# A change to a kernel

A Trainium2 kernel in raw Bass. Each change is traced through the code before it is run; then its result is given, and at the end why.

## The inputs

From the reference program:

~~~python
D_MODEL = 2048
BATCH = 1
SEQ = 256
DEPTH = 2
GRID_W = 64
CTX_LEN = 256
HEAD_DIM = 128
N_GROUPS = 4
GROUP_HEADS = D_MODEL // (N_GROUPS * HEAD_DIM)
GROUP_WIDTH = GROUP_HEADS * HEAD_DIM
MIX_WIDTH = N_GROUPS * GROUP_WIDTH
KV_HEADS = 2
KV_WIDTH = KV_HEADS * HEAD_DIM
DIFF_DIM = HEAD_DIM // 2
WINDOW = 128
Q_BLOCK = 128
NA_WIN_H = 8
NA_WIN_W = 16
NA_COL_BLOCK = 16
NA_KEY_COLS = NA_COL_BLOCK + NA_WIN_W
ROPE_THETA = 10000.0
EPS = 1e-6
NEG_INF = -1e30
IN_SIZES = (GROUP_WIDTH, GROUP_WIDTH, GROUP_WIDTH,
            GROUP_WIDTH, KV_WIDTH, KV_WIDTH,
            GROUP_WIDTH, GROUP_WIDTH, GROUP_WIDTH,
            GROUP_WIDTH, KV_WIDTH, KV_WIDTH,
            MIX_WIDTH)
IN_WIDTH = sum(IN_SIZES)
DEPTH_2 = 1
CHUNK = 64
N_META = 16
D_SSM = D_MODEL // 2
SSM_GROUP = 16
N_SSM_GROUPS = D_SSM // SSM_GROUP
SSM_STATE = 64
DT_MIN = 1e-3
DT_MAX = 1e-1
MLA_HEADS = 8
QK_NOPE = 128
QK_ROPE = 64
V_HEAD = 128
Q_LORA = 512
KV_LORA = 256
ROPE_BASE = 10000.0
def setup_inputs(seed=0):
    out = dict(first_inputs(seed))
    for name, value in second_inputs(seed + 1).items():
        if name != "x":
            out[name + "_2"] = value
    return out
def setup_inputs(seed=0):
    import zlib
    import numpy as np
    out = dict(_drawn_inputs(seed))
    spreads = {}
    factors = {'win_sink': 8.0,
     'qk_q_norm_g': 8.0,
     'qk_k_norm_g': 6.682,
     'lam_re_2': 162.552,
     'lam_im_2': 23.048,
     'log_dt_2': 21.616,
     'b_re_2': 8.0,
     'b_im_2': 8.0,
     'c_re_2': 8.0,
     'c_im_2': 8.0}
    for name, (base, spread) in spreads.items():
        noise = np.random.default_rng([zlib.crc32(name.encode()), seed]).standard_normal(out[name].shape)
        drawn = base * np.exp(spread * noise) if base else spread * noise
        out[name] = __import__('jax').numpy.asarray(drawn.astype(out[name].dtype))
    for name, factor in factors.items():
        out[name] = (out[name] * factor).astype(out[name].dtype)
    return out
~~~

## The kernel

This version passes the check below. Parts that the changes do not touch are left out, as marked.

~~~python
import math
import numpy as np
import concourse.bass as bass
from concourse import mybir
F32 = mybir.dt.float32
F32R = mybir.dt.float32r
ALU = mybir.AluOpType
ACT = mybir.ActivationFunctionType
AX = mybir.AxisListType
P = 128
D = 2048
KT = D // P
DEPTH = 2
LAT, CTX = 256, 256
NT = (LAT + CTX) // P
LT = LAT // P
GRID = 64
HD = 128
HEADS = 4
SUB = 64
CH = 512
# ... lines 22 to 24 left out
MASKED = -1e30
# ... lines 26 to 28 left out
KP = PIECE // CH
# ... lines 30 to 36 left out
META = 16
T2 = META + LAT
Q0 = META - 2
TQ = T2 - Q0
DS = 1024
ST = DS // P
SJ = 32
MH = 8
QL, KL = 512, 256
# ... lines 46 to 52 left out
    at = 0
# ... lines 54 to 64 left out
    at = 0
    for name, n in entries:
        CONST[name] = (at, at + n)
        at += n
    return at
NCONST = _constants(("ident", P), ("ones", P), ("minus_half", 1))
NCONST1 = _constants(("cos_h", LT * SUB), ("sin_h", LT * SUB), ("cos_s", LT * 32), ("sin_s", LT * 32),
                     ("win_mask", LT * LAT))
# ... lines 73 to 79 stand in the diff
ROPE = {"diff": "sub", "win": "head", "na": None, "qk": "head"}
MOD_FIRST = 2 * MODC // 3
MOD_PIECES = MOD_FIRST * KT // KP
MOD_SLOTS = 8
MOD_ORDER = (0, 4, 1, 5, 2, 6, 3, 7)
def weight_plan(A):
    plan = [A["w_in"][0, c, g] for first in range(0, KT // KP, 2) for c in IN_ORDER[:2] for g in (first, first + 1)]
    for l in range(DEPTH):
        for c in IN_ORDER[0 if l else 1:]:
# ... lines 89 to 100 stand in the diff
    for f in range(FT):
        plan.extend(A["w_up"][half * FT + f, g] for half in range(2) for g in range(2))
    for c in range(4):
        plan.extend(A["w_down"][c, g] for g in range(FT // KP))
        plan.append(A["w_down_end"][c])
    return plan
START = (None, 0)
class Events:
    def __init__(self):
        self.when, self.counted = {}, False
    def at(self, *event):
        if not self.counted or event == (None,):
            return START
        return self.when[event]
# ... lines 115 to 125 left out
class Bank:
# ... lines 127 to 130 left out
    def claim(self, *use):
        if use not in self.earlier:
            self.earlier[use], self.now = self.now, use
        before = self.earlier[use]
        return START if before is None else self.events.at("free", *before)
# ... lines 136 to 140 left out
class Seen:
    def __init__(self):
        self.value = {}
    def new(self, *points):
        for sem, n in points:
            if n and n > self.value.get(sem.name, 0):
                self.value[sem.name] = n
                yield sem, n
# ... lines 149 to 151 left out
    def __init__(self, t, words, at=0):
        self.t, self.words, self.at = t, words, at
    def one(self, words):
        at = self.at
# ... lines 156 to 165 left out
class Order:
# ... lines 167 to 171 left out
        self.turned, self.side_work, self.background, self.feature_work, self.delayed = [], [], [], [], []
        self.clock, self.credit, self.pace = 0, 0.0, 1.0
        self.acc, self.acc_banks, self.on_scalar = 3, 4, False
        self.projections, self.row, self.scratch, self.unit, self.pb = 0, 0, 0, 0, 0
        self.turn = [0, 1]
# ... lines 177 to 183 left out
    def do(self, *step):
        self.steps.append(step)
# ... lines 186 to 199 left out
    def take(self):
        n = self.taken
        self.taken += 1
        self.finish_split()
        while self.split < min(self.pieces, n + HALVES) and self.split < self.loaded:
            self.do("high", self.split)
            self.low_todo.append(self.split)
            self.split += 1
            if self.split <= n + 1:
                self.finish_split()
        if n not in self.split_have:
            self.finish_split()
        return n
    def advance(self, works):
        try:
            next(works[0])
        except StopIteration:
            works.pop(0)
# ... lines 218 to 228 left out
    def side(self, work=1.0):
        self.clock += 1
        while self.delayed and self.delayed[0][0] <= self.clock:
            self.late()
        if self.turned:
            if self.turned[0][0] < self.clock:
                self.do(*self.turned.pop(0)[1])
        elif self.side_work:
            self.credit += self.pace * work
            while self.side_work and self.credit >= 1.0:
                self.credit -= 1.0
                self.advance(self.side_work)
        if self.tables_beside and self.tables and self.clock % TABLE_EVERY == 0:
            self.advance(self.tables)
        if self.background and self.clock % (8 if self.side_work else 3) == 0:
            self.advance(self.background)
        self.finish_split()
# ... lines 246 to 249 left out
    def next_acc(self):
        self.acc = (self.acc + 1) % self.acc_banks
        return self.acc
    def rows(self):
# ... lines 254 to 257 left out
    def turns(self, which):
# ... lines 259 to 288 left out
        for _ in range(MOD_SLOTS):
# ... lines 290 to 347 left out
    def modulation(self):
# ... lines 349 to 354 left out
        i, row, held = 0, -1, None
        for l, q, blocks in rounds:
            if q != held:
                row, held = row + 1, q
# ... lines 359 to 365 left out
            for j in blocks:
                first = q == (3 if l and j < 2 * KT else 0)
# ... lines 368 to 388 left out
    def stream_end(self, l, stream):
        tiles = range(stream * LT, stream * LT + LT)
        for step, at in (("row_scale", l), ("new_h", l), ("scale_rows", l + 1), ("rows_scaled", l + 1)):
# ... lines 392 to 399 left out
        for _ in range(CONTEXT_AFTER):
# ... lines 401 to 450 left out
    def attention(self, l, g, kind, kvh, tiles):
        units = [(t, h) for t in tiles for h in range(HEADS)]
        first = self.unit
# ... lines 454 to 511 left out
    def layer(self, l):
        tiles = tuple(range(NT))
        qtiles = tiles if l < DEPTH - 1 else tiles[:LT]
        for place, g in enumerate(PLACES):
            kind, kvh, parts = GROUPS[g]
# ... lines 517 to 619 left out
    def columns(self, use, bank, pieces, x, x0, t0, t1):
        for g in range(pieces):
            m = self.take()
            self.do("columns", use, bank, m, 0, KT // 2, 8 * g, 8 * pieces - 1, x, x0, t0, t1, True)
            self.side(2.9)
    def gained(self, name, f):
        self.do("gain_high", name, f)
        self.gained_end()
        self.to_gain.append(("gain_low", name, f))
    def gained_end(self):
        while self.to_gain:
            self.do(*self.to_gain.pop())
    def sum_squares(self, name, f, n, bank):
        self.do("square_sum", name, f, n, bank, self.squares.get(f % 2))
        self.squares[f % 2] = ("squares_added", name, f)
    def row_mean(self, name, n, bank):
        self.do("row_mean", name, n, bank, self.rb_before)
        self.rb_before = ("norm_turned", name)
# ... lines 638 to 640 left out
    def second_block(self):
        self.acc_banks = 3
        self.u_ready, self.in2_done = 0, False
        self.squares, self.rb_before, self.to_gain = {}, None, []
        self.side_work, self.credit = [], 0.0
        for f in range(KT):
            self.do("h_turn", f, 3 + f % 5, self.copies())
            self.gained("mix", f)
        self.gained_end()
# ... lines 650 to 659 stand in the diff
                self.do("b_part", 0)
            if i == 1:
                self.row_turn("mix")
                self.do("row_spread", "mix")
                self.do("b_part", 1)
                self.do("c_blocks")
            if i == 2:
                for m in range(2):
                    for at in range(0, ST, 4):
                        self.do("b_turn", m, at, 3 + (2 * m + at // 4) % 2, self.copies())
                self.side_work.append(self.scan())
                self.pace = SCAN_PACE
            if i >= 2:
                while held:
# ... lines 674 to 740 stand in the diff
        self.do("half_b")
        for ct in range(ST):
            bank = self.next_acc()
            self.columns(("glu", ct), bank, 1, "g", 0, 0, TQ)
            if ct > 1:
                self.sum_squares("ssm", ct - 2, ST, 7)
            self.do("glu", ct, bank)
            self.gained("ssm", ct)
# ... lines 749 to 754 stand in the diff
            bank = self.next_acc()
            self.columns(("out2", name, ct), bank, 1, name, ST, 0, TQ)
            held.append(("add_h", name, ct, bank))
            if name == "ssm" and ct > 3:
                self.sum_squares("ffn", ct - 4, KT, 7)
            if summed < ST:
                for f in range(summed, min(summed + 4, ST)):
                    self.sum_squares(name, f, ST, sums)
                summed = min(summed + 4, ST)
# ... lines 764 to 784 left out
        self.acc_banks = 4
# ... lines 786 to 809 left out
def build(nc, A, out):
    def semaphore(name):
        return nc.semaphore(name).__enter__()
    def tensor(name, words, dtype=F32):
        held = nc.sbuf_tensor(name, [P, words], dtype)
        return held, held.__enter__()
    events = Events()
    at = events.at
    signals = []
    def signal(name):
        signals.append(Signal(events, semaphore(name)))
        return signals[-1]
    def loading(name):
        signals.append(Signal(events, semaphore(name), 16))
        return signals[-1]
    banks = [Bank(events, nc.psum_tensor(f"bank{i}", [P, CH], F32).__enter__()) for i in range(8)]
    small_words = 208
    common_words = RAW * PIECE + NCONST + NVEC + 2 * 3 * KT * 2 + 2 * KT * 2 + small_words + 4 * SJ
    _, common_t = tensor("common", common_words + KT * T2)
    _, split_t = tensor("split_weights", 2 * HALVES * PIECE, F32R)
# ... lines 830 to 921 left out
    q_nope = q_nope_words.rearrange("p (h t) -> p h t", t=TQ)
# ... lines 923 to 935 left out
    mpt = [late_words[:, 2 * T2:2 * T2 + 3 * P].rearrange("p (a b) -> p a b", b=P),
# ... lines 937 to 940 left out
    mla_cols = [small.one(4) for _ in range(4)]
# ... lines 942 to 949 left out
    mla_p = mp + tmp2
# ... lines 951 to 956 left out
    _, act_r = tensor("gated_split", 2 * FT * LAT, F32R)
    act_s = act_r[:, :].rearrange("p (s f t) -> p s f t", s=2, f=FT)
    ffn_words = 6 * LAT + 4 * TQ + LT * D
    _, ffn_t = tensor("ffn_work", ffn_words)
# ... lines 961 to 968 left out
    _, end_t = tensor("final_work", D + CH)
    fin_g, square_out = end_t[:, 0:D], end_t[:, D:D + CH]
    ssf, rsf = small.one(LT * 4), small.one(LT)
    def in2_into(ct):
        if ct < ST:
            return u_t[:, ct, :], ("u_ready", ct)
        if ct < ST + QL // P:
            return qa_t[:, ct - ST, :], ("qa_ready", ct - ST)
        if ct < ST + (QL + KL) // P:
            return kva_t[:, ct - ST - QL // P, :], ("kva_ready", ct - ST - QL // P)
        return pe_tmps[0], ("pe_in", "k")
    norms = dict(
        mix=(h_t, KT, D, "mix_g", x_s, 0, 0, T2, "h_ready"), qa=(qa_t, QL // P, QL, "qa_g", qa_s, 0, 0, T2, "qa_ready"),
        kva=(kva_t, KL // P, KL, "kva_g", kva_s, 0, 0, T2, "kva_ready"),
        attn=(q_nope, ST, DS, "attn_g", x_s, ST, 0, TQ, "o_ready"), ssm=(u_t, ST, DS, "ssm_g", x_s, ST, Q0, T2, "ya_ready"),
# ... lines 984 to 995 stand in the diff
    def layer_free(l, last=NT - 1):
        return (at("scaled", l, last), at("kept")) if l else (at("mod_used", MOD_PIECES - 1),)
    def part_free(l, g, part):
        place = PLACES.index(g)
        if part == "q" and place % 2:
            return (hid_free(l) if place == 1 else at("valued", order.group_ends[(l, 1)]),)
        if place == 0:
# ... lines 1003 to 1026 left out
    def tensor_program(e):
        seen = Seen()
# ... lines 1029 to 1100 left out
        def scores_diff(u, l, g, t, h, pb):
            k0 = 0 if t < LT else LAT
            for s_ in range(2):
                sb, part = banks[4 + s_], slice(s_ * SUB, (s_ + 1) * SUB)
# ... lines 1105 to 1109 left out
        def scores(u, l, g, kind, kvh, t, h, pb):
            k0 = 0 if t < LT else LAT
            sb = banks[4 + u % 2]
# ... lines 1113 to 1124 left out
        def values(u, l, g, kvh, t, h):
            ob, k0, hk = banks[7], 0 if t < LT else LT, h // (HEADS // kvh)
# ... lines 1127 to 1147 left out
        def h_turn(f, bank, on_scalar):
# ... lines 1149 to 1154 left out
            done.then_inc(*stream_turned.tick(("h_turned", f)))
        def row_turn(name, cols_before):
# ... lines 1157 to 1161 left out
            for j, x0 in enumerate(range(0, w, P)):
                x1 = min(x0 + P, w)
# ... lines 1164 to 1176 left out
        def b_turn(m, i0, bank, on_scalar):
# ... lines 1178 to 1183 left out
            done.then_inc(*ssm_turned.tick(("b_turned", m, i0)))
        def columns(use, bank, m, w0, kt, k0, last, x, x0, t0, t1, ends):
            hi, lo = split_piece(m)
            acc, src = banks[bank], moving[x]
            ready = ("g_split",) if x == "g" else ("normed", x)
            for s, n in seen.new(at("lo", m), acc.claim("columns", *use)):
                e.wait_ge(s, n)
            for k in range(kt):
                kk, words = k0 + k, slice(w0 + k * P, w0 + (k + 1) * P)
                for s, n in seen.new(at(*ready, kk)):
                    e.wait_ge(s, n)
                done = triple(acc[:, 0:t1 - t0], (hi[:, words], lo[:, words]),
                              (src[:, 0, x0 + kk, t0:t1], src[:, 1, x0 + kk, t0:t1]), kk == 0, kk == last)
            names = [("used", m)] * ends + [("columns", *use)] * (k0 + kt - 1 == last)
            if names:
                done.then_inc(*products_done.tick(*names))
        def scan_feed(j):
            rows, i = slice(32 * (j % 4), 32 * (j % 4) + 32), j // 4
            for m in range(2):
# ... lines 1203 to 1206 left out
                e.matmul(bank[:, 0:T2], bt[m][rows, i, :], u_t[rows, i, :], start=True, stop=True).then_inc(
                    *scan_fed.tick(("scan_fed", m, j)))
        def scan_read(j):
            rows, bank = slice(32 * (j % 4), 32 * (j % 4) + 32), banks[7]
# ... lines 1211 to 1213 left out
            e.matmul(bank[rows, 0:T2], c_im[:, j, :], scan_h[:, 1, :], start=False, stop=True,
                     tile_position=(0, rows.start)).then_inc(*scan_summed.tick(("scan_y", j)))
# ... lines 1216 to 1221 left out
        def turn_pe(which, bank):
# ... lines 1223 to 1227 left out
        def v_products(c, n_, bank, m):
            hi, lo = split_piece(m)
            for s, n in seen.new(at("lo", m), at("normed", "kva", 0), at("normed", "kva", 1), at("padded"),
                                 banks[bank].claim("v", c, n_)):
                e.wait_ge(s, n)
            for k in range(2):
                words = slice(k * CH, (k + 1) * CH)
                done = triple(banks[bank][:, :], tuple(kva_s[:, s, k, n_ * P:(n_ + 1) * P] for s in range(2)),
                              (hi[:, words], lo[:, words]), k == 0, k == 1)
# ... lines 1237 to 1243 stand in the diff
            e.matmul(sb[0:rows, 0:keys], q_nope[:, h, a:a + rows], k_nope[:, h, 0:keys], start=True, stop=False)
            e.matmul(sb[0:rows, 0:keys], q_pe[hp, h // 2, a:a + rows], k_pe[hp, 0:keys], start=False, stop=True).then_inc(
# ... lines 1246 to 1252 stand in the diff
                x1 = min(x0 + P, keys)
                done = e.transpose(tb[0:x1 - x0, j * P:j * P + rows], mla_p[x % 4][0:rows, x0:x1], ident[0:rows, 0:rows])
# ... lines 1255 to 1262 stand in the diff
                done = e.matmul(ob[:, a:a + rows], v_rows[j][0:x1 - x0, h * HD:(h + 1) * HD], mpt[x % 2][0:x1 - x0, j, 0:rows],
                                start=j == 0, stop=j == len(starts) - 1)
            done.then_inc(*mla_valued.tick(("mla_valued", x)))
        def ffn_begin():
            for s, n in seen.new(at("h2_ready", KT - 1), at("row_kept", "ffn")):
                e.wait_ge(s, n)
        def h_rows_turn(t, c, bank, on_scalar):
            tb = banks[bank]
# ... lines 1271 to 1286 left out
        tasks = dict(begin=begin, mod_products=mod_products, mod_turn=mod_turn, x_turn=x_turn, normed_turn=normed_turn,
# ... lines 1288 to 1291 left out
                     mla_values=mla_values, ffn_begin=ffn_begin, h_rows=h_rows_turn, down=down)
# ... lines 1293 to 1297 left out
    features_made, heads_made, maxima_done, probs_combined, outputs_made, stream_made = (
# ... lines 1299 to 1302 left out
    def vector_program(e):
        seen = Seen()
# ... lines 1305 to 1322 left out
        def scale_rows(l, t):
# ... lines 1324 to 1326 left out
            e.tensor_scalar(r, r, 1.0 / D, EPS, ALU.mult, ALU.add).then_inc(*features_made.tick(("row_mean", l, t)))
# ... lines 1328 to 1332 left out
        def ssm_parameters():
# ... lines 1334 to 1350 left out
            e.tensor_scalar(k["ph"], k["ph"], 1.0 / (2.0 * math.pi), None, ALU.mult).then_inc(*ssm_made.tick())
# ... lines 1352 to 1438 left out
        def mod_scale(l, i):
            tiles = slice(0, KT) if l else slice(4 * i, 4 * i + 4)
            first, last = (0, KT) if l else (4 * i, 4 * i + 4)
# ... lines 1442 to 1444 left out
            e.tensor_scalar(scaled_g[l][:, tiles, :], mod_all[l][:, KT + first:KT + last, :], 1.0, None, ALU.add).then_inc(
                *modulation_scaled.tick())
            e.wait_ge(*modulation_scaled.last())
            e.tensor_tensor(scaled_g[l][:, tiles, :], scaled_g[l][:, tiles, :],
                            bc(vecs[:, g0 + first:g0 + last], 2, (P, width, 2)), ALU.mult).then_inc(
# ... lines 1450 to 1505 left out
            e.tensor_reduce(hs, h3((turn_a, turn_b)[x % 2][:, 0:w]), AX.X, ALU.add).then_inc(*heads_made.tick(("turn", x)))
# ... lines 1507 to 1521 left out
        def rotate_heads(l, nh, rope, p, t, bank, r, x, z):
            half = (SUB if rope == "sub" else HD) // 2
# ... lines 1524 to 1567 left out
        def scores(u, l, g, kind, kvh, t, h, pb):
            n_, m, sb, scale = NT * P - (0 if t < LT else LAT), mx[u % 4], banks[4 + u % 2], HD ** -0.5
# ... lines 1570 to 1604 left out
        def heads_out(u, l, g, kind, t, r):
            ob, dst, tile = banks[7], hid[:, t, g * CH:(g + 1) * CH], u // HEADS
# ... lines 1607 to 1630 left out
        def heads_scaled(u, l, g, t, r):
# ... lines 1632 to 1640 left out
            e.scalar_tensor_tensor(out=h3(o), in0=h3(o), scalar=(0.8 - 0.6 * math.exp(-0.3 * l)) - 1.0,
                                   in1=bc(subln, 1, (P, HEADS, HD)), op0=ALU.mult, op1=ALU.mult).then_inc(
# ... lines 1643 to 1694 left out
        def b_part(m):
            crb, cib = bc(ssm_cr, 2, (P, SJ, 16)), bc(ssm_ci, 2, (P, SJ, 16))
            x1, x2, op = ((raw_bre, raw_bim, ALU.subtract), (raw_bim, raw_bre, ALU.add))[m]
            for s, n in seen.new(at("ssm_in"), at("coefficients", "ci"), at("zeroed"), ssm_made.last()):
                e.wait_ge(s, n)
            e.tensor_tensor(j3(bar_a), j3(x1), crb, ALU.mult).then_inc(*ssm_made.tick())
            e.tensor_tensor(j3(bar_b), j3(x2), cib, ALU.mult).then_inc(*ssm_made.tick())
            e.wait_ge(*ssm_made.last())
            for s_ in range(2):
                half = slice(s_ * SUB, (s_ + 1) * SUB)
                e.tensor_tensor(blocks[half, m, :, s_, :], j3(bar_a[half]), j3(bar_b[half]), op).then_inc(
                    *ssm_made.tick(*[("b_blocks",)] * (m * s_)))
        def h_mean():
            for j, (x0, x1) in enumerate(row_blocks):
# ... lines 1709 to 1711 left out
                e.tensor_scalar(c, c, 1.0 / D, EPS, ALU.mult, ALU.add).then_inc(*norms_made.tick(("norm_mean", "mix", j)))
# ... lines 1713 to 1719 left out
        def row_mean(name, n_, bank, rb_before):
            w, width = norms[name][7] - norms[name][6], norms[name][2]
            for s, n in seen.new(at("squares_added", name, n_ - 1), point(rb_before)):
                e.wait_ge(s, n)
            e.tensor_scalar(rb2[:, 0:w], banks[bank][:, 0:w], 1.0 / width, norm_eps.get(name, EPS), ALU.mult, ALU.add).then_inc(
                *norms_made.tick(("norm_row", name), ("free", "sum", name)))
        def row_turn(name, cols_before):
# ... lines 1727 to 1732 left out
            for j, x0 in enumerate(starts):
                x1 = min(x0 + P, w)
                names = [("free", "norm", name)] * (j == len(starts) - 1)
                e.tensor_copy(norm_cols[0:x1 - x0, j:j + 1], tb[0:x1 - x0, j * P:j * P + 1]).then_inc(
# ... lines 1737 to 1762 left out
        def c_blocks():
            for s, n in seen.new(at("c_zeroed"), at("ssm_in")):
                e.wait_ge(s, n)
            for s_ in range(2):
                half = slice(s_ * SUB, (s_ + 1) * SUB)
                names = [("c_ready",)] * s_
                e.tensor_copy(c_re[half, :, s_ * 16:s_ * 16 + 16], j3(raw_cre[half])).then_inc(*ssm_made.tick())
                e.tensor_scalar(c_im[half, :, s_ * 16:s_ * 16 + 16], j3(raw_cim[half]), -1.0, None, ALU.mult).then_inc(
# ... lines 1771 to 1818 left out
        def in2_out(ct, bank):
# ... lines 1820 to 1824 left out
        def turn_pe(which, bank):
            src, dst, t0 = (pe_tmps[0], k_pe, 0) if which == "k" else (pe_tmps[(which + 1) % 3][:, 0:TQ], q_pe[:, which, :], Q0)
            t = turn_tmp[:, 0:T2 - t0]
            for s, n in seen.new(at("consts_2"), at("pe_in", which), at(*h_turned)):
                e.wait_ge(s, n)
            e.tensor_tensor(dst, src, cut(consts2, "pe_cos")[:, t0:T2], ALU.mult).then_inc(*block_made.tick())
            for s, n in seen.new(at("pe_turned", which), at("pe_ready", which - 1 if which else "k") if which != "k" else START):
                e.wait_ge(s, n)
            e.tensor_tensor(t, banks[bank][:, 0:T2 - t0], cut(consts2, "pe_sin")[:, t0:T2], ALU.mult).then_inc(
                *block_made.tick(("free", "turn_pe", which)))
            e.wait_ge(*block_made.last())
# ... lines 1836 to 1842 stand in the diff
                for s, n in seen.new(at("normed", "kva", KL // P - 1), at("normed", "qa", QL // P - 1)):
                    e.wait_ge(s, n)
            if rows == P:
                e.scalar_tensor_tensor(out=pr, in0=sb[:, 0:keys], scalar=mscale, in1=cut(consts2, "mla_mask")[:, n_ * T2:n_ * T2 + keys],
                                       op0=ALU.mult, op1=ALU.add).then_inc(*mla_masked.tick(("free", "mla", x)))
            else:
                e.tensor_scalar(pr, sb[0:rows, 0:keys], mscale, None, ALU.mult).then_inc(*mla_masked.tick(("free", "mla", x)))
# ... lines 1850 to 1852 left out
            e.tensor_reduce(mm[:, 0:1], pr, AX.X, ALU.max).then_inc(*mla_masked.tick())
            e.wait_ge(*mla_masked.last())
            e.tensor_scalar(mm[:, 0:1], mm[:, 0:1], -1.0, None, ALU.mult).then_inc(*mla_masked.tick(("mla_maximum", x)))
        def mla_scale(x):
            mm = mla_cols[x % 4][0:mla_tiles[x % 3][1]]
            for s, n in seen.new(at("mla_exp", x)):
                e.wait_ge(s, n)
            e.reciprocal(mm[:, 2:3], mm[:, 1:2]).then_inc(*mla_masked.tick(("mla_inverse", x)))
        def add_h(name, ct, bank):
# ... lines 1862 to 1866 left out
            e.tensor_tensor(t, banks[bank][:, 0:TQ], kept_rows[name][:, 0:TQ], ALU.mult).then_inc(
                *block_made.tick(("free", "columns", "out2", name, ct)))
            e.wait_ge(*block_made.last())
            e.tensor_tensor(h_t[:, ct, Q0:T2], h_t[:, ct, Q0:T2], t, ALU.add).then_inc(*block_made.tick((after, ct)))
# ... lines 1871 to 1881 left out
        def gated(f, bg, bv):
# ... lines 1883 to 1887 left out
            e.tensor_tensor(gate, banks[bg][:, 0:TQ], row3, ALU.mult).then_inc(
# ... lines 1889 to 1891 left out
            e.tensor_tensor(val, banks[bv][:, 0:LAT], half_row[:, META - Q0:TQ], ALU.mult).then_inc(
# ... lines 1893 to 1937 left out
        tasks = dict(begin=begin, low=low, scale_rows=scale_rows, rows_scaled=rows_scaled, ssm_parameters=ssm_parameters, tables_end=tables_end,
# ... lines 1939 to 1943 left out
                     row_mean=row_mean, row_turn=row_turn, norm_features=norm_features, in2_out=in2_out,
                     b_turn=b_turn, c_blocks=c_blocks, scan_in=scan_in, scan_run=scan_run, scan_out=scan_out, gelu=gelu,
                     turn_pe=turn_pe, mla_scores=mla_scores, mla_scale=mla_scale, add_h=add_h, half_b=halve_b,
# ... lines 1947 to 1964 left out
    def scalar_program(e):
        seen = Seen()
# ... lines 1967 to 1980 left out
        def high(m):
# ... lines 1982 to 1984 left out
            e.activation(split_slots[:, 0, i, 0:words], raw_slots[:, m % RAW, 0:words], ACT.Copy).then_inc(
# ... lines 1986 to 2114 left out
        def turn_heads(l, g, part, nh, t, r):
# ... lines 2116 to 2118 left out
            e.activation(dst[:, 0:nh, t * P:(t + 1) * P], banks[6][:, 0:nh * HD].rearrange("p (h q) -> p h q", q=P),
                         ACT.Copy).then_inc(*heads_kept.tick(("head", l, g, part, t), ("free", "heads", r)))
# ... lines 2121 to 2138 left out
        def scores(u, l, g, kind, kvh, t, h, pb):
            n_, m, sb, scale = NT * P - (0 if t < LT else LAT), mx[u % 4], banks[4 + u % 2], HD ** -0.5
            src, sc, names = sb[:, 0:n_], scale, [("free", "score", u, 0)]
            if pb is not None:
                for s, n in seen.new(at("score", u, 0), at("biased", u)):
                    e.wait_ge(s, n)
                e.activation(probs_b[:, LAT:], sb[:, LAT:n_], ACT.Copy, scale=scale).then_inc(
# ... lines 2146 to 2154 left out
        def turn_probs(u, t, on_scalar, kind):
# ... lines 2156 to 2160 left out
            e.activation(probs_t[u % 2][:, 0:w], banks[6][:, 0:w], ACT.Copy).then_inc(
# ... lines 2162 to 2184 left out
        def gate_rows(l, c, stream, r):
            for s, n in seen.new(at("gate_rows_made", l, c, stream), point(order.row_before[r])):
                e.wait_ge(s, n)
            e.activation(rows_buf[stream], banks[4 + stream][:, :], ACT.Copy).then_inc(
# ... lines 2189 to 2208 left out
        def h_turn(f, bank, on_scalar):
# ... lines 2210 to 2213 left out
            e.activation(h_t[:, f, :], banks[bank][:, 0:T2], ACT.Copy).then_inc(
                *columns_kept.tick(("h_ready", f), ("free", "h_turn", f)))
        def h_square():
            for j, rows in enumerate((meta, h_lat[:, 0, :], h_lat[:, 1, :])):
# ... lines 2218 to 2220 left out
                e.activation(square_junk[0:n_], rows, ACT.Square, accum_out=norm_cols[0:n_, j:j + 1]).then_inc(
                    *squares_made.tick(("h_squares", j)))
        def gain_high(name, f):
# ... lines 2224 to 2226 left out
            e.activation(dst[:, 0, d_f + f, 0:t1 - t0], src[:, f, t0:t1], ACT.Copy, scale=col(gain, f)).then_inc(
                *norms_high.tick(("gain_high", name, f)))
        def row_spread(name):
# ... lines 2230 to 2235 left out
            e.activation(kept_rows[name][:, 0:w], banks[6][:, 0:w], ACT.Copy).then_inc(
                *columns_kept.tick(*ends[0 if name != "ffn" else 2:]))
            if name == "ffn":
                e.activation(half_row, banks[6][:, 0:w], ACT.Copy, scale=0.5).then_inc(*columns_kept.tick(*ends))
        def norm_features(name):
            _, n_, _, _, dst, d_f, t0, t1, _ = norms[name]
            for f in range(n_):
                for s, n in seen.new(at("norm_gained", name, f)):
                    e.wait_ge(s, n)
                e.activation(dst[:, 0, d_f + f, 0:t1 - t0], tmp2[f % 2][:, 0:t1 - t0], ACT.Copy).then_inc(
# ... lines 2246 to 2251 left out
        def b_turn(m, i0, bank, on_scalar):
# ... lines 2253 to 2256 left out
            e.activation(bt[m][:, i0:i0 + 4, :], banks[bank][:, :].rearrange("p (i q) -> p i q", q=P), ACT.Copy).then_inc(
                *columns_kept.tick(("b_ready", m, i0), ("free", "b_turn", m, i0)))
        def gelu(i, stage):
            y, t = u_t[:, i, :], gelu_t
            if stage == 0:
                for s, n in seen.new(at("scan_sum", i)):
                    e.wait_ge(s, n)
                e.activation(t, y, ACT.Square, scale=math.sqrt(0.044715)).then_inc(*scans_shaped.tick(("gelu_square", i)))
            elif stage == 1:
                for s, n in seen.new(at("gelu_inner", i)):
                    e.wait_ge(s, n)
                e.activation(t, t, ACT.Tanh, scale=math.sqrt(2.0 / math.pi)).then_inc(*scans_shaped.tick(("gelu_tanh", i)))
            elif stage == 3:
                for s, n in seen.new(at("g_ready", i), at(*last_in2)):
                    e.wait_ge(s, n)
                e.activation(x_s[:, 0, i, 0:TQ], y[:, Q0:T2], ACT.Copy, scale=0.5).then_inc(*norms_high.tick(("g_high", i)))
        def pad_kva():
            e.activation(kva_s[:, :, :, T2:VK].rearrange("p s k t -> p (s k) t"), bc(ident[:, 0:VK - T2], 1, (P, 4, VK - T2)),
                         ACT.Copy, scale=0.0).then_inc(*columns_kept.tick(("padded",)))
        def q_out(h, bank):
            for s, n in seen.new(at("columns", "q", h), at(*blocks_turned)):
                e.wait_ge(s, n)
            e.activation(q_nope[:, h, :], banks[bank][:, 0:TQ], ACT.Copy).then_inc(
                *columns_kept.tick(("qn_ready", h), ("free", "columns", "q", h)))
        def q_pe_out(i, bank):
            for s, n in seen.new(at("columns", "q", MH + i), at("pe_ready", i - 3 if i > 2 else "k")):
                e.wait_ge(s, n)
            e.activation(pe_tmps[(i + 1) % 3][:, 0:TQ], banks[bank][:, 0:TQ], ACT.Copy).then_inc(
                *columns_kept.tick(("pe_in", i), ("free", "columns", "q", MH + i)))
        def k_out(h, bank):
            for s, n in seen.new(at("columns", "kn", h), at(*h_turned)):
                e.wait_ge(s, n)
            e.activation(k_nope[:, h, :], banks[bank][:, 0:T2], ACT.Copy).then_inc(
                *columns_kept.tick(("kn_ready", h), ("free", "columns", "kn", h)))
        def v_products(c, n_, bank, m):
            for s, n in seen.new(at("v_summed", c, n_), at(*h_turned)):
                e.wait_ge(s, n)
            e.activation(v_rows[n_][:, c * CH:(c + 1) * CH], banks[bank][:, :], ACT.Copy).then_inc(
                *columns_kept.tick(("v_made", c, n_), ("free", "v", c, n_)))
        def mla_scores(x):
            _, rows, keys = mla_tiles[x % 3]
            pr, mm = mla_p[x % 4][0:rows, 0:keys], mla_cols[x % 4][0:rows]
            for s, n in seen.new(at("mla_maximum", x)):
                e.wait_ge(s, n)
            e.activation(pr, pr, ACT.Exp, bias=mm[:, 0:1], accum_out=mm[:, 1:2]).then_inc(*mla_exps.tick(("mla_exp", x)))
        def mla_scale(x):
            _, rows, keys = mla_tiles[x % 3]
            pr, mm = mla_p[x % 4][0:rows, 0:keys], mla_cols[x % 4][0:rows]
            for s, n in seen.new(at("mla_inverse", x), at("mla_exp", x)):
                e.wait_ge(s, n)
            e.activation(pr, pr, ACT.Copy, scale=mm[:, 2:3]).then_inc(*mla_exps.tick(("mla_scaled", x)))
        def mla_turn(x):
            _, rows, keys = mla_tiles[x % 3]
            starts = range(0, keys, P)
            before = point(order.squares_before_mla) if x == 1 else at("mla_valued", x - 2) if x else START
            for s, n in seen.new(at("mla_turned", x), before):
                e.wait_ge(s, n)
# ... lines 2314 to 2320 stand in the diff
            if n_ < 2:
# ... lines 2322 to 2328 stand in the diff
                                 at("ya_ready", ct - 2) if ct > 1 else at("mla_turned", MH * 3 - 4 + ct)):
                e.wait_ge(s, n)
            e.activation(glu_tmp[ct % 2], banks[bank][:, 0:TQ], ACT.Tanh, scale=0.5, bias=half_b[:, ct:ct + 1]).then_inc(
                *columns_kept.tick(("glu_tanh", ct), ("free", "columns", "glu", ct)))
        def ffn_begin():
            for s, n in seen.new(at("row_kept", "ffn"), at("columns", "out2", "ssm", KT - 1)):
                e.wait_ge(s, n)
        def gated(f, bg, bv):
# ... lines 2337 to 2346 left out
            e.activation(act_s[:, 0, f, :], b, ACT.Copy).then_inc(*gates_shaped.tick(("act_high", f)))
        def h_rows_turn(t, c, bank, on_scalar):
# ... lines 2349 to 2352 left out
            e.activation(h_rows[:, t, c * CH:(c + 1) * CH], banks[bank][:, :], ACT.Copy).then_inc(
# ... lines 2354 to 2365 left out
        tasks = dict(begin=begin, high=high, ssm_parameters=ssm_parameters, steps=steps_load, scale_rows=scale_rows, table=table,
# ... lines 2367 to 2374 left out
                     v_products=v_products, mla_scores=mla_scores, mla_scale=mla_scale, mla_turn=mla_turn, mla_values=mla_values,
# ... lines 2376 to 2383 left out
        seen = Seen()
# ... lines 2385 to 2476 left out
        seen = Seen()
# ... lines 2478 to 2526 left out
def shape_constants():
# ... lines 2528 to 2550 left out
    mm = np.where(chunk[None, :] <= chunk[META:, None], 0.0, MASKED)
    put("mla_mask", mm.reshape(LT, P, T2).transpose(1, 0, 2))
    turn = np.zeros((64, 64), np.float32)
# ... lines 2554 to 2567 left out
def lay_out(i):
    f = {n: np.asarray(a) for n, a in i.items()}
    def tiles(a):
# ... lines 2571 to 2594 left out
    w_q = f["w_q_b_2"][0].reshape(QL, MH, 192)
    w_q = np.concatenate([w_q[:, :, :P].reshape(QL, -1), w_q[:, :, P:].reshape(QL, -1)], 1)
# ... lines 2597 to 2644 left out
~~~

## The check

Each version is built for the chip and then run in the instruction-level simulator with its race detector on. The run must end, and the outputs must be finite and agree with the reference within bounds. A version can fail by a data race, a semaphore race, a deadlock, NaN or inf, wrong values, a read of memory that it has not written, or a refusal by the build. The simulator fills memory that was never written with NaN and refuses most reads of bytes that still belong to an earlier tile.

## Change 1, to the kernel above

~~~diff
--- before.py
+++ after.py
@@ -73,7 +73,9 @@
 NCONST2 = _constants(("mla_mask", LT * T2), ("pe_turn", P), ("pe_cos", T2), ("pe_sin", T2))
 FIRST_ONLY = ("cos_h", "sin_h", "cos_s", "sin_s", "win_mask")
 BOTH = ("ident", "ones", "minus_half")
-IN2_ORDER = (*range(4), *range(ST, ST + (QL + KL) // P), *range(4, ST))
+KPE = ST + (QL + KL) // P
+BEFORE_MLA = (*(("in2", ct) for ct in (0, 1, *range(ST, KPE + 1), 2, 3)), ("q", 4), ("q", 5), ("kn", 0), ("v", 0), ("q", 0))
+BESIDE_MLA = (("q", 1), ("kn", 1), ("v", 1), ("in2", 4), ("q", 2), ("in2", 5), ("q", 3), ("in2", 6), ("in2", 7))
 IN_ORDER = (0, 1, 2, 10, 5, 6, 7, 12, 3, 4, 11, 8, 9, 13)
 PLACES = (0, 2, 1, 3)
 GROUPS = (("diff", HEADS, ("q", "k", "v")), ("win", 2, ("q", "kv")), ("na", HEADS, ("q", "k", "v")), ("qk", 2, ("q", "kv")))
@@ -89,12 +91,13 @@
             plan.extend(A["w_in"][l, c, g] for g in range(KT // KP))
         for c in (*range(4), 3)[:4 if l else 5]:
             plan.extend(A["w_out"][l, c, g] for g in range(KT // KP))
-    for c in IN2_ORDER:
-        plan.extend(A["w_in2"][c, g] for g in range(2))
-    plan.extend(A["w_kpe"][0, g] for g in range(2))
-    plan.extend(A["w_q"][g] for g in range(MH * 192 // P // 2))
-    plan.extend(A["w_kn"][g] for g in range(2))
-    plan.extend(A["w_v"][c, 0] for c in range(2))
+    for kind, n in BEFORE_MLA + BESIDE_MLA:
+        if kind == "in2":
+            plan.extend(A["w_in2"][n, g] if n < KPE else A["w_kpe"][0, g] for g in range(2))
+        elif kind == "v":
+            plan.append(A["w_v"][n, 0])
+        else:
+            plan.append(A["w_q" if kind == "q" else "w_kn"][n])
     plan.extend(A["w_out2"][c, 1] for c in range(KT))
     plan.extend(A["w_glu"][c] for c in range(ST))
     plan.extend(A["w_out2"][c, 0] for c in range(KT))
@@ -650,10 +653,17 @@
         self.do("second_loads")
         self.do("h_square")
         held = []
-        for i, ct in enumerate((*IN2_ORDER, ST + (QL + KL) // P)):
+        self.turns_pe, self.tiles_made, self.unit_work = [(0, "k")], 0, []
+        self.heads_ready, self.heads_made = 0, []
+        for i, (kind, n) in enumerate(BEFORE_MLA):
+            if kind != "in2":
+                if kind == "kn":
+                    self.do("pad_kva")
+                self.head_parts(kind, n)
+                continue
             bank = self.next_acc()
-            self.columns(("in2", ct), bank, 2, "mix", 0, 0, T2)
-            held.append(("in2_out", ct, bank))
+            self.columns(("in2", n), bank, 2, "mix", 0, 0, T2)
+            held.append(("in2_out", n, bank))
             if i == 0:
                 self.do("h_mean")
                 self.do("b_blocks")
@@ -674,67 +684,42 @@
                     step = held.pop(0)
                     self.do(*step)
                     self.u_ready += step[1] < ST
-            for name, n, first in (("qa", QL // P, 9), ("kva", KL // P, 11)):
+            for name, tiles, first in (("qa", QL // P, 7), ("kva", KL // P, 9)):
                 if i == first:
                     bank = self.next_acc()
-                    for f in range(n):
-                        self.sum_squares(name, f, n, bank)
-                    self.row_mean(name, n, bank)
+                    for f in range(tiles):
+                        self.sum_squares(name, f, tiles, bank)
+                    self.row_mean(name, tiles, bank)
                     self.row_turn(name)
                 if i == first + 1:
                     self.do("row_spread", name)
                     self.do("norm_features", name)
+        self.squares_before_mla = self.squares[1]
+        self.acc_banks = 2
+        self.unit_work.append(self.mla())
+        for kind, n in BESIDE_MLA:
+            if kind == "in2":
+                bank = self.next_acc()
+                for g in range(2):
+                    m = self.take()
+                    for half in range(2):
+                        k0 = 8 * g + 4 * half
+                        self.do("columns", ("in2", n), bank, m, 4 * P * half, 4, k0, KT - 1, "mix", 0, 0, T2, half == 1)
+                        self.side(1.45)
+                        self.units(2)
+                self.do("in2_out", n, bank)
+                self.u_ready += 1
+            else:
+                self.head_parts(kind, n)
         self.in2_done = True
-        self.do("pad_kva")
-        turns = [(0, "k")]
-        taken_by = 0
-        def turn(wait):
-            if turns and turns[0][0] + wait < taken_by:
-                self.do("turn_pe", turns.pop(0)[1], self.next_acc())
-        for grp in range(6):
-            m = self.take()
-            for s in range(2):
-                n = 2 * grp + s
-                bank = self.next_acc()
-                self.do("columns", ("q", n), bank, m, s * CH, 4, 0, 3, "qa", 0, Q0, T2, s == 1)
-                taken_by += 1
-                turn(0 if n < MH else 1)
-                if n < MH:
-                    self.do("q_out", n, bank)
-                else:
-                    self.do("q_pe_out", n - MH, bank)
-                    turns.append((taken_by, n - MH))
-                self.side(1.5)
-        for grp in range(2):
-            m = self.take()
-            for s in range(4):
-                bank = self.next_acc()
-                self.do("columns", ("kn", 4 * grp + s), bank, m, s * 2 * P, 2, 0, 1, "kva", 0, 0, T2, s == 3)
-                taken_by += 1
-                turn(1)
-                self.do("k_out", 4 * grp + s, bank)
-                self.side(0.8)
-        for c in range(2):
-            m = self.take()
-            for n in range(3):
-                bank = self.next_acc()
-                self.do("v_products", c, n, bank, m)
-                self.side(1.4)
+        while self.unit_work:
+            self.units(1)
+            self.side(1.0)
+        for h in self.heads_made:
+            self.gained("attn", h)
+        self.gained_end()
+        self.acc_banks = 3
         units = MH * 3
-        self.squares_before_mla = self.squares[1]
-        for x in range(units + 4):
-            if x < units:
-                self.do("mla_scores", x)
-            if 0 <= x - 1 < units:
-                self.do("mla_scale", x - 1)
-            if 0 <= x - 3 < units:
-                self.do("mla_turn", x - 3)
-            self.side(2.0)
-            if 0 <= x - 4 < units:
-                self.do("mla_values", x - 4)
-                if (x - 4) % 3 == 2:
-                    self.gained("attn", (x - 4) // 3)
-        self.gained_end()
         self.squares = {0: ("mla_valued", units - 1), 1: ("mla_valued", units - 1)}
         self.add_projected("attn", 0, 6)
         self.side_all()
@@ -749,6 +734,56 @@
         self.gained_end()
         self.add_projected("ssm", ST - 2, 7)
         self.gained_end()
+    def units(self, n):
+        for _ in range(n):
+            if self.unit_work:
+                self.advance(self.unit_work)
+                self.credit += self.pace * (len(self.side_work) > 0)
+    def turn_pe_later(self, wait):
+        if self.turns_pe and self.turns_pe[0][0] + wait < self.tiles_made:
+            self.do("turn_pe", self.turns_pe.pop(0)[1], self.next_acc())
+    def head_parts(self, kind, grp):
+        m = self.take()
+        for s in range(dict(q=2, kn=4, v=3)[kind]):
+            bank = self.next_acc()
+            if kind == "q":
+                n = 2 * grp + s
+                self.do("columns", ("q", n), bank, m, s * CH, 4, 0, 3, "qa", 0, Q0, T2, s == 1)
+            elif kind == "kn":
+                n = 4 * grp + s
+                self.do("columns", ("kn", n), bank, m, s * 2 * P, 2, 0, 1, "kva", 0, 0, T2, s == 3)
+            else:
+                self.do("v_products", grp, s, bank, m)
+            self.tiles_made += 1
+            self.turn_pe_later(1)
+            if kind == "q" and n < MH:
+                self.do("q_out", n, bank)
+            elif kind == "q":
+                self.do("q_pe_out", n - MH, bank)
+                self.turns_pe.append((self.tiles_made, n - MH))
+            elif kind == "kn":
+                self.do("k_out", n, bank)
+            self.side(dict(q=1.5, kn=0.8, v=1.4)[kind])
+            self.units(1 if kind == "kn" else 2)
+        if kind == "q" and grp < MH // 2:
+            self.heads_ready = 2 * grp + 2
+    def mla(self):
+        units = MH * 3
+        for x in range(units + 4):
+            while x < units and self.heads_ready <= x // 3:
+                yield
+            if x < units:
+                self.do("mla_scores", x)
+            if 0 <= x - 1 < units:
+                self.do("mla_scale", x - 1)
+            if 0 <= x - 3 < units:
+                self.do("mla_turn", x - 3)
+            yield
+            if 0 <= x - 4 < units:
+                self.do("mla_values", x - 4)
+                if (x - 4) % 3 == 2:
+                    self.heads_made.append((x - 4) // 3)
+            yield
     def add_projected(self, name, summed, sums):
         held, spread_at = [], KT
         for ct in range(KT):
@@ -984,12 +1019,12 @@
         ffn=(h_t, KT, D, "ffn_g", xf_s, 0, Q0, T2, "h2_ready"))
     norm_eps = dict(ssm=16 * EPS)
     kept_rows = dict(mix=rows2[0], attn=rows2[1], ssm=rows2[0], ffn=row3)
-    last_in2 = ("columns", "in2", ST + (QL + KL) // P)
+    last_in2 = ("columns", "in2", ST - 1)
     into_free = dict(attn=(last_in2,), ssm=(("columns", "out2", "attn", KT - 1),),
                      ffn=(("normed", "ssm", ST - 1), ("squared", "ssm", ST - 1)))
     moving = dict(mix=x_s, qa=qa_s, kva=kva_s, attn=x_s, ssm=x_s, g=x_s, ffn=xf_s)
     last_tile = [NT - 1, LT - 1]
-    blocks_turned, v_made, h_turned = ("b_turned", 1, ST - 4), ("v_made", 1, 2), ("h_turned", KT - 1)
+    blocks_turned, h_turned = ("b_turned", 1, ST - 4), ("h_turned", KT - 1)
     plan = weight_plan(A)
     order = Order(len(plan))
     steps = order.whole()
@@ -1237,7 +1272,7 @@
             done.then_inc(*products_done.tick(("v_summed", c, n_), *[("used", m)] * (n_ == 2)))
         def mla_scores(x):
             h, (a, rows, keys) = x // 3, mla_tiles[x % 3]
-            sb, hp = banks[1 + x % 2], slice((h % 2) * SUB, (h % 2) * SUB + SUB)
+            sb, hp = banks[2], slice((h % 2) * SUB, (h % 2) * SUB + SUB)
             for s, n in seen.new(at("qn_ready", h), at("kn_ready", h), at("pe_ready", h // 2), at("pe_ready", "k"),
                                  sb.claim("mla", x)):
                 e.wait_ge(s, n)
@@ -1246,7 +1281,7 @@
                 *mla_scored.tick(("mla_scored", x)))
         def mla_turn(x):
             _, rows, keys = mla_tiles[x % 3]
-            tb = banks[5 + x % 2]
+            tb = banks[5]
             for s, n in seen.new(at("mla_scaled", x), tb.claim("mla_turn", x)):
                 e.wait_ge(s, n)
             for j, x0 in enumerate(range(0, keys, P)):
@@ -1255,8 +1290,8 @@
             done.then_inc(*mla_turned.tick(("mla_turned", x)))
         def mla_values(x):
             h, (a, rows, keys) = x // 3, mla_tiles[x % 3]
-            ob, starts = banks[0], range(0, keys, P)
-            for s, n in seen.new(at("mla_probs_t", x), at(*v_made), ob.claim("mla_values", h)):
+            ob, starts = banks[6], range(0, keys, P)
+            for s, n in seen.new(at("mla_probs_t", x), at("v_made", h // 4, 2), ob.claim("mla_values", h)):
                 e.wait_ge(s, n)
             for j, x0 in enumerate(starts):
                 x1 = min(x0 + P, keys)
@@ -1836,7 +1871,7 @@
             e.tensor_tensor(dst, dst, t, ALU.add).then_inc(*block_made.tick(("pe_ready", which)))
         def mla_scores(x):
             n_, (a, rows, keys) = x % 3, mla_tiles[x % 3]
-            sb, pr, mm, mscale = banks[1 + x % 2], mla_p[x % 4][0:rows, 0:keys], mla_cols[x % 4][0:rows], 1.0 / math.sqrt(HD + SUB)
+            sb, pr, mm, mscale = banks[2], mla_p[x % 4][0:rows, 0:keys], mla_cols[x % 4][0:rows], 1.0 / math.sqrt(HD + SUB)
             for s, n in seen.new(at("mla_scored", x), at("mla_turned", x - 4) if x > 3 else at("pe_ready", 3)):
                 e.wait_ge(s, n)
             if x < 4:
@@ -2314,7 +2349,7 @@
             for j, x0 in enumerate(starts):
                 x1 = min(x0 + P, keys)
                 names = [("mla_probs_t", x), ("free", "mla_turn", x)] * (j == len(starts) - 1)
-                e.activation(mpt[x % 2][0:x1 - x0, j, 0:rows], banks[5 + x % 2][0:x1 - x0, j * P:j * P + rows], ACT.Copy).then_inc(
+                e.activation(mpt[x % 2][0:x1 - x0, j, 0:rows], banks[5][0:x1 - x0, j * P:j * P + rows], ACT.Copy).then_inc(
                     *mla_exps.tick(*names))
         def mla_values(x):
             h, n_ = divmod(x, 3)
@@ -2322,7 +2357,7 @@
                 return
             for s, n in seen.new(at("mla_valued", x)):
                 e.wait_ge(s, n)
-            e.activation(q_nope[:, h, 0:TQ], banks[0][:, 0:TQ], ACT.Copy).then_inc(
+            e.activation(q_nope[:, h, 0:TQ], banks[6][:, 0:TQ], ACT.Copy).then_inc(
                 *mla_exps.tick(("o_ready", h), ("free", "mla_values", h)))
         def glu(ct, bank):
             for s, n in seen.new(at("columns", "glu", ct), at("half_b"),
~~~

### Trace

1. Hunks in order.
- Order constants: `IN2_ORDER` gives way to `BEFORE_MLA` and `BESIDE_MLA`, with KPE = 8+6 = 14.
- Weight plan: follows the two lists.
- `second_block`: head projections (q, kn, v) move ahead of or between in2 tiles 4 to 7. `acc_banks` becomes 2 beside the MLA units.
- New methods: `units`, `turn_pe_later`, `head_parts`, `mla`.
- `last_in2` becomes in2 tile 7, and `v_made` is dropped.
- Banks: MLA scores go to bank 2, transposes to bank 5, values to bank 6, with matching edits on the vector and scalar engines.

2. Does the plan match the takes? `BEFORE_MLA` holds in2 0, 1, 8..14, 2, 3, then q4, q5, kn0, v0, q0. `BESIDE_MLA` holds q1, kn1, v1, in2 4, q2, in2 5, q3, in2 6, in2 7. That is 15 in2 tiles at two pieces each, six q pieces, two kn and two v. `head_parts` takes one piece per call and in2 takes two, in the same list order, so the piece indices agree.

3. Norm positions. qa tiles are in2 8..11 at i=2..5, and kva tiles are 12, 13 at i=6, 7. From i=2 `while held` drains everything, including the current tile. The qa sums at i=7 and spread at i=8, and the kva sums at i=9 and spread at i=10, therefore come after their inputs. Index 10 is still an in2 entry, so the `continue` skips nothing needed. q4 at i=11 follows both norms.

4. Split in2 columns beside MLA. For g=0,1 and half=0,1, k0 is 0, 4, 8, 12 and w0 is 0 or 512. `kk == 0` starts only at k0=0 and `kk == last` stops only at 15. The `("columns","in2",n)` name falls on the k0=12 call, and `("used", m)` on half 1. A 1024-word piece is read over 0..511 and then 512..1023. `claim` with the same use repeated returns the same predecessor. No `next_acc` lies between the four calls in the printed lines, since `units` emits MLA steps on banks 2, 5 and 6 only. The accumulation keeps its bank.

5. Bank rotation from acc=3 with three banks: in2 0→1, 1→2, 8→0, 9→1, 10→2, 11→0, 12→1, 13→2, qa sum→0, 14→1, in2 2→2, kva sum→0, in2 3→1. Then q8→2, q9→0, turn k→1, q10→2, turn 0→0, q11→1, turn 1→2, kn0→0, turn 2→1, kn1→2, turn 3→0, kn2→1, kn3→2, v→0,1,2, q0→0,1. With two banks the next is 0. Bank 2 was last held by v n=2, freed by scalar `("free","v",0,2)`. `sb.claim("mla", 0)` waits for that.

6. Single score bank: tensor scores x claim bank 2 after `("free","mla",x-1)`, ticked by the vector instruction that reads it. That step is emitted one trip earlier, so the wait can be met, and it keeps the PE write of scores x and the DVE read of scores x-1 in bank 2 apart. Bank 5: transpose x waits for `("free","mla_turn",x-1)`, named only on the scalar's last copy, and the scalar copies complete in order. Bank 6: three tiles of one head write disjoint columns. A later start clears written bits, not data, as the Trainium skill's PSUM page states, and the earlier tile is already complete. The next head waits for `("free","mla_values",h-1)`. The scalar read of bank 6 waits for `mla_valued` of the head's third tile. Other users of 5 and 6 in the printed lines come before (row turn and spread) or after (the attn sum). All three engines name the new banks consistently.

7. Are operands made before heads use them? Heads 0, 1 need q0, kn0 and v0, all in `BEFORE_MLA`. Heads 2, 3 use q1. Heads 4, 5 open after q2, which follows kn1 and v1; heads 6, 7 open after q3. `heads_ready <= x // 3` holds the generator until then: x=6 needs heads_ready above 2. The wait `at("v_made", h // 4, 2)` names v chunk 0 for h=0..3 and 1 for h=4..7, which matches the 512-word columns. Scalar instructions complete in order, so n=2 covers n=0, 1.

8. MLA buffers: the first trip has scores 0. Trip x=3 turns 0; trip 4 gives values 0. Vector scores x wait for `mla_turned` x-4, emitted at trip x-1. Scalar turn x waits for `mla_valued` x-2, emitted at an earlier trip. Last trip x=27 gives values 23. All these waits point backwards in the step list.

9. `turn_pe` order, traced because q4 now comes first. Tile 1 (n=8): `0 + 1 < 1` is false, so `q_pe_out` 0 is issued before the k turn. Scalar then waits for `at("pe_ready", ... else "k")`. Tile 2 (n=9) issues turn k. So scalar sits blocked on an event whose vector step is emitted later, with one `side(1.5)` between. Is there a cycle? Tensor needs a bank freed by vector `row_mean` and one freed by vector `in2_out`, neither scalar. The q4 `high` steps come from `take`, before `q_pe_out`, so a `low` in that gap has its source. The danger is a gelu stage in that one side call: if its vector half waited on the new scalar square, vector could not reach turn k. The scan's emission lines and `SCAN_PACE` are left out, so this cannot be settled. `u_ready` is 2 until i=9, 3 in i=10, 4 afterwards, so a gelu of feature tile 2 would need its four groups in i=10 and that call.

10. Remaining pe order: turn k at tile 2, turn 0 at tile 3, `q_pe_out` 3 at tile 4 waiting for `pe_ready` 0, turn 1 at tile 4, turns 2 and 3 at tiles 5 and 6. pe buffer 0 holds k, then i=2 reuses it after `pe_ready` k. All are emitted before MLA, and vector scores x<4 wait for `pe_ready` 3.

11. `x_s` reuse: in2 4..7 read mix features while MLA runs. attn gains write `x_s` from index 8, and g writes 0..7. `into_free` and gelu stage 3 wait for `last_in2`, now tile 7, the final reader. The attn gains are emitted after the loop. `in2_done` is set after that loop too; how scan reads it is left out.

12. Earlier writes: `k_nope`, `v_rows` and `q_nope` are now written before in2 ends. Their waits are `h_turned` and `blocks_turned`, both earlier. The KPE `in2_out` into `pe_tmps[0]` moves to i=8, before the kva norm. Layout lines 830 to 921, 923 to 935 and 937 to 940 are left out, so an alias there cannot be checked.

13. `mpt` reuse: x=1 waits for `squares_before_mla`, the kva f=1 sum, recorded after i=9. Afterwards both square slots are set to `mla_valued` 23.

14. Weighing: no printed line shows a certain fault. First among possible ones is a hang at step 9, needing a gelu stage in one side call; next an unseen alias of step 12. The riskiest new access is in2's reading of `x_s` beside MLA, closed by `last_in2 = ("columns", "in2", ST - 1)`. A pass is the forecast.

Verdict before the run: it passes the check (chance of passing: 66 in 100).

### Result

The version passed the check. It also gave the right result on a Trainium2 chip.

## Why change 1 passed

A near version deadlocked:

~~~text
DeadlockException: Deadlock detected!
simulate(): machine quiescent with 47 timeline(s) still parked — deadlock:
  core 0 I-12039: parked on SemWait { wait: SyncWait { sync_type: semaphore, id: 112, ant_name: Some("scan_summed"), wait_mode: sem_ge_imm, wait_value: Some(12), wait_reg: None }, receive_overhead_ns: 7 }
  core 0 I-23671: parked on SemWait { wait: SyncWait { sync_type: semaphore, id: 145, ant_name: Some("columns_kept"), wait_mode: sem_ge_imm, wait_value: Some(34), wait_reg: None }, receive_overhead_ns: 29 }
[cut]
~~~

From that version to this one:

~~~diff
--- before.py
+++ after.py
@@ -1025,5 +1025,5 @@
     moving = dict(mix=x_s, qa=qa_s, kva=kva_s, attn=x_s, ssm=x_s, g=x_s, ffn=xf_s)
     last_tile = [NT - 1, LT - 1]
-    blocks_turned, v_made, h_turned = ("b_turned", 1, ST - 4), ("v_made", 1, 2), ("h_turned", KT - 1)
+    blocks_turned, h_turned = ("b_turned", 1, ST - 4), ("h_turned", KT - 1)
     plan = weight_plan(A)
     order = Order(len(plan))
@@ -1292,5 +1292,5 @@
             h, (a, rows, keys) = x // 3, mla_tiles[x % 3]
             ob, starts = banks[6], range(0, keys, P)
-            for s, n in seen.new(at("mla_probs_t", x), at(*v_made), ob.claim("mla_values", h)):
+            for s, n in seen.new(at("mla_probs_t", x), at("v_made", h // 4, 2), ob.claim("mla_values", h)):
                 e.wait_ge(s, n)
             for j, x0 in enumerate(starts):
~~~

The change starts MLA before all of v exists, so it could most easily have broken at the first `mla_values`.

The generator gives values 0 on its tenth advance (second half of trip 4). q1 spends four advances (two tiles, two each), kn1 four (four tiles, one each). The first v1 tile's `units(2)` gives the ninth and tenth. Values 0 is therefore emitted after `v_products` (1, 0) but before (1, 1) and (1, 2).

The near version waits there for `at(*v_made)`, that is ("v_made", 1, 2). The scalar engine ticks that event only after ("v_summed", 1, 2), which the tensor engine produces later in its own program. The tensor engine would wait for itself. A parked wait on `columns_kept`, the semaphore that `v_made` ticks, fits this; it is likely I-23671, as the message names no engine. The `scan_summed` wait is likely downstream.

The passing line asks for `at("v_made", h // 4, 2)`. Heads 0 to 3 need only v chunk 0, issued in `BEFORE_MLA`. Values 12, head 4's first, comes no earlier than advance 34, while v1 ends at 14. The deciding rule comes from the code: an in-order program must not wait on an event that depends on its own later instruction.

The trace in hindsight. The forecast was right. Step 7 decided it: v0 precedes the units, and `h // 4` selects the chunk that the head reads. It did not count where values 0 falls among the v1 tiles, and step 14 named `x_s` as the riskiest access instead.



Step 5's start "From acc=3" rests on left-out lines: it is the constructor's value, and the value on entering `second_block` is not printed. The waits that `claim` gives hold for any start; which tile last held bank 2 depends on it. Steps 9, 11 and 12 also rest on left-out scan, gelu and layout lines, as they say.

The simulator pass settles, for the simulator, the hang doubted in step 9 and the alias doubted in step 12. The chip run gave the right result.

To carry over. When a consumer is interleaved with the production of its operand, count at which emitted step its first use falls, and check that each wait covers the part it reads and depends on nothing issued later in the same engine's program.
